# A change to a kernel

A Trainium2 kernel in Tile for eight cores. Each change is traced through the code before it is run; then its result is given, and at the end why.

## The inputs

From the reference program:

~~~python
D_MODEL = 1024
BATCH = 1
SEQ = 256
DEPTH = 1
HEAD_DIM = 64
FOX_HEADS = 8
NSA_HEADS = 8
NSA_KV_HEADS = 2
CMP_BLOCK = 32
CMP_STRIDE = 16
CMP_HIDDEN = 256
SLC_BLOCK = 64
SLC_TOPK = 16
WINDOW = 512
Q_BLOCK = 128
N_GROUPS = 4
EXPERTS_PER_GROUP = 4
N_EXPERTS = N_GROUPS * EXPERTS_PER_GROUP
TOP_K_IN_GROUP = 2
D_EXPERT = 512
RMS_EPS = 1e-6
NEG_INF = -1e30
FORCE_SCORE = 1e4
FOX_W = FOX_HEADS * HEAD_DIM
NSA_W = NSA_HEADS * HEAD_DIM
NSA_KV_W = NSA_KV_HEADS * HEAD_DIM
IN_COLS = (FOX_W, FOX_W, FOX_W, FOX_HEADS,
           NSA_W, NSA_KV_W, NSA_KV_W, NSA_KV_W, NSA_KV_W, NSA_KV_W, NSA_KV_W, 3 * NSA_HEADS,
           D_MODEL, D_MODEL)
D_IN = sum(IN_COLS)
kernel_name = "hybrid_fox_nsa_hiermoe_block"
~~~

The reference program's inputs, by name, type and shape, before any split over the cores:

~~~text
x: bfloat16 [1, 256, 1024]
norm_mix_g: bfloat16 [1, 1024]
w_in: bfloat16 [1, 1024, 4896]
b_forget: bfloat16 [1, 8]
fox_q_g: bfloat16 [1, 64]
fox_k_g: bfloat16 [1, 64]
nsa_q_g: bfloat16 [1, 64]
nsa_k_g: bfloat16 [1, 64]
cmp_k_w1: bfloat16 [1, 2048, 256]
cmp_k_w2: bfloat16 [1, 256, 64]
cmp_k_pos: bfloat16 [1, 32, 64]
cmp_v_w1: bfloat16 [1, 2048, 256]
cmp_v_w2: bfloat16 [1, 256, 64]
cmp_v_pos: bfloat16 [1, 32, 64]
w_fox_up: bfloat16 [1, 512, 1024]
w_nsa_up: bfloat16 [1, 512, 1024]
w_out: bfloat16 [1, 1024, 1024]
norm_ffn_g: bfloat16 [1, 1024]
w_group: bfloat16 [1, 1024, 4]
b_group: bfloat16 [1, 4]
w_router: bfloat16 [1, 1024, 16]
b_router: bfloat16 [1, 16]
w_gate: bfloat16 [1, 16, 1024, 512]
w_up: bfloat16 [1, 16, 1024, 512]
w_down: bfloat16 [1, 16, 512, 1024]
~~~

## The kernel

This version passes the check below.

~~~python
import numpy as np
import ml_dtypes
from concourse import mybir
import concourse.bass as bass
C8 = ("core_a", "core_b", "hbm")
BF = mybir.dt.bfloat16
F16 = mybir.dt.float16
F32 = mybir.dt.float32
F32R = mybir.dt.float32r
I32 = mybir.dt.int32
ALU = mybir.AluOpType
ACTF = mybir.ActivationFunctionType
AX = mybir.AxisListType
CAP = 64
GELU_C = 0.7978845608028654
def input_shard_spec():
    return {
        "w_fox_up": (None, None, C8),
        "w_nsa_up": (None, None, C8),
        "w_out": (None, None, C8),
        "cmp_k_w1": (None, "core_b", None),
        "cmp_v_w1": (None, "core_b", None),
        "cmp_k_pos": (None, "core_b", None),
        "cmp_v_pos": (None, "core_b", None),
        "norm_ffn_g": (None, C8),
        "w_group": (None, C8, None),
        "w_router": (None, C8, None),
        "b_forget": (None, C8),
    }
def make_consts():
    i = np.arange(128)
    iota = np.broadcast_to(np.arange(64.0), (128, 64))
    end = np.arange(16) * 16 + 31
    cm = [np.where(end[None, :] > (i[:, None] + 128 * t), -1e30, 0.0) for t in range(2)]
    valid = (i[:, None] >= 31).astype(float)
    c = np.concatenate([iota, cm[0], cm[1], valid, valid * 0], axis=1)
    slopes = 2.0 ** -(np.arange(8) + 1.0)
    al = slopes[:, None] * np.concatenate([np.arange(256), end])[None, :]
    return c.astype(ml_dtypes.bfloat16), al.astype(ml_dtypes.bfloat16)
def kernel(tc, ins, outs):
    nc = tc.nc
    with tc.tile_pool(name="sb", bufs=1) as sb, \
            tc.tile_pool(name="rot", bufs=2) as rot, \
            tc.tile_pool(name="psp", bufs=8, space=bass.MemoryType.PSUM) as psp, \
            tc.manual_schedule(engines={mybir.EngineType.PE, mybir.EngineType.DVE, mybir.EngineType.Activation, mybir.EngineType.Pool, mybir.EngineType.SP}):
        body(tc, nc, ins, outs[0], sb, rot, psp)
def body(tc, nc, ins, out, sb, rot, psp):
    V, A, G, T, SY = nc.vector, nc.scalar, nc.gpsimd, nc.tensor, nc.sync
    cb_np, al_np = make_consts()
    cb_dram = nc.inline_tensor(cb_np)
    al_dram = nc.inline_tensor(al_np.astype(np.float32))
    def S(shape, dt, name):
        return sb.tile(shape, dt, name=name)
    def P(shape, dt, name):
        return psp.tile(shape, dt, name=name, tag="ps")
    hall = S([128, 8, 64], F32, "hall")
    kall = [S([65, 8, 128], F32, f"kall{t}") for t in range(2)]
    vall = S([128, 8, 128], F16, "vall")
    oall = [S([128, 8, 128], F16, f"oall{t}") for t in range(2)]
    mall = [S([128, 8, 128], F16, f"mall{t}") for t in range(2)]
    xall2 = S([128, 2, 8, 128], F16, "xall")
    xall = [xall2[:, t] for t in range(2)]
    sall = S([128, 8, 2], F32, "sall")
    yall = [S([128, 8, 64], BF, f"yall{h}") for h in range(2)]
    wr = S([128, 8, 20], BF, "wr")
    rall = [S([128, 8, 128], BF, f"rall{t}") for t in range(2)]
    with tc.collective(replica_groups=[list(range(8))],
                       shared_outs=[wr[:], hall[:], kall[0][0:64], kall[1][0:64], vall[:], oall[0][:], oall[1][:], mall[0][:], mall[1][:], xall2[:], sall[:], yall[0][:], yall[1][:], rall[0][:], rall[1][:]],
                       sems=16) as cc:
        nsem = [0]
        def gather(dst, src, pattern="R p f -> S p R f", how="repeat"):
            s = cc.sems[nsem[0]]
            nsem[0] += 1
            inc = cc.remote_dma_broadcast_einops(dst, src, remote_sem=s, **{how: pattern})
            return s, inc, dst
        def arrive(h):
            cc.wait_inc(h[0], h[1], acquire=[h[2]])
        def after(a, b, sync=True):
            tc.add_manual_dep(a.ins, b.ins.name, mybir.DependencyInfo(mybir.DependencyClass.Sync if sync else mybir.DependencyClass.NoSync, mybir.DependencyReason.DATA), reason="order")
        xt = [S([128, 1024], BF, f"x{t}") for t in range(2)]
        stg0 = S([8, 128], BF, "stg0")
        SY.dma_start(out=xt[0][:], in_=ins["x"][0, 0:128, :])
        A.dma_start(out=stg0[:], in_=ins["norm_mix_g"][0].rearrange("(a p) -> a p", p=128))
        A.dma_start(out=xt[1][:], in_=ins["x"][0, 128:256, :])
        ones = S([128, 128], BF, "ones")
        V.memset(ones[:], 1.0)
        wb = S([128, 512], BF, "wb")
        V.memset(wb[:], 0.0)
        ident = S([128, 128], BF, "ident")
        G.affine_select(ident[:], ones[:], pattern=[[-1, 128]], compare_op=ALU.is_equal, fill=0.0, base=0, channel_multiplier=1)
        ident = ident[:]
        upper = S([128, 128], BF, "upper")
        G.affine_select(upper[:], ones[:], pattern=[[1, 128]], compare_op=ALU.is_ge, fill=0.0, base=0, channel_multiplier=-1)
        upper = upper[:]
        cstrict = S([128, 128], BF, "cstrict")
        G.affine_select(cstrict[:], ones[:], pattern=[[1, 128]], compare_op=ALU.is_ge, fill=0.0, base=-1, channel_multiplier=-1)
        cstrict = cstrict[:]
        mask = S([128, 128], BF, "mask")
        G.affine_select(mask[:], wb[:, 0:128], pattern=[[-1, 128]], compare_op=ALU.is_ge, fill=-1e30, base=0, channel_multiplier=1)
        mask = mask[:]
        mhalf = S([128, 4], F32, "mhalf")
        V.memset(mhalf[:], -0.5)
        dum = S([1, 2], F32, "dum")
        V.memset(dum[:], 0.0)
        stg = S([13, 128], BF, "stg")
        V.memset(stg[:], 0.0)
        keep = S([128, 1], F32, "keep")
        V.memset(keep[:], 1.0)
        onef = S([128, 128], F32, "onef")
        V.memset(onef[:], 1.0)
        qf = S([65, 256], F32, "qf")
        kf = S([65, 256], F32, "kf")
        qn = S([65, 256], F32, "qn")
        kcn = S([65, 16], F32, "kcn")
        hpart = S([128, 64], F32, "hpart")
        V.memset(qf[64:65, :], 1.0)
        V.memset(qn[64:65, :], 1.0)
        V.memset(hpart[:], 0.0)
        A.activation(dum[:], dum[:], ACTF.Softplus)
        idf = S([128, 128], F32, "idf")
        V.tensor_copy(idf[:], ident)
        idh = S([128, 128], F16, "idh")
        V.tensor_copy(idh[:], ident)
        pid = nc.partition_id()
        grp = pid // 4
        sub = pid % 4
        W = ins["w_in"][0].rearrange("(a p) f -> p a f", p=128)
        def rsq(dst, src):
            G.tensor_tensor(dst, src, mhalf[0:src.shape[0], 0:src.shape[1]], op=ALU.pow)
        half = pid % 2
        wA = S([128, 8, 192], BF, "wA")
        wB = S([128, 8, 196], BF, "wB")
        queue = []
        def load(dst, src, depth=3):
            d = SY.dma_start(out=dst, in_=src)
            if depth and len(queue) >= depth:
                after(d, queue[-depth])
            queue.append(d)
            return d
        def win(dst, off, n, depth=0):
            load(dst, W[:, :, bass.ds(off, n)], depth)
        win(wA[:, :, 0:64], pid * 64, 64)
        win(wA[:, :, 64:128], pid * 64 + 512, 64)
        win(wB[:, :, 68:132], 2312 + 128 * sub + 64 * grp, 64)
        win(wB[:, :, 132:164], 2056 + 64 * grp + 32 * half, 32)
        win(wB[:, :, 164:196], 2184 + 64 * grp + 32 * half, 32)
        win(wB[:, :, 0:64], pid * 64 + 1544, 64)
        win(wB[:, :, 64:65], pid + 1536, 1)
        win(wB[:, :, 65:68], pid * 3 + 2824, 3)
        w1 = S([128, 2, 4, 256], BF, "w1")
        for i, n in enumerate(("cmp_k_w1", "cmp_v_w1")):
            src = ins[n][0].rearrange("(j q d) h -> q d j h", j=4, q=4)[:, bass.ds(half * 32, 32)]
            for q in range(4):
                load(w1[32 * q:32 * q + 32, i], src[q], 0)
            if i == 0:
                win(wA[:, :, 128:192], pid * 64 + 1024, 64)
                wg2 = S([128, 8, 2, 128], BF, "wg2")
                win(wg2[:, :, 0, :], pid * 128 + 2848, 128)
        w2 = S([128, 2, 2, 64], BF, "w2")
        load(w2[:, 0], ins["cmp_k_w2"][0].rearrange("(j p) h -> p j h", p=128), 0)
        load(w2[:, 1], ins["cmp_v_w2"][0].rearrange("(j p) h -> p j h", p=128), 0)
        win(wg2[:, :, 1, :], pid * 128 + 3872, 128)
        cb = S([128, cb_np.shape[1]], BF, "cb")
        SY.dma_start(out=cb[:], in_=cb_dram[:, :])
        bfor = S([128, 1], BF, "bfor")
        G.dma_start(out=bfor[:], in_=ins["b_forget"][0].partition_broadcast(128))
        for i, n in enumerate(("cmp_k_pos", "cmp_v_pos")):
            G.dma_start(out=stg[4 * i:4 * i + 4, :].rearrange("j (q d) -> j q d", q=4), in_=ins[n][0].rearrange("(j q) d -> j q d", q=4)[:, :, bass.ds(half * 32, 32)])
        for r, n in ((8, "fox_q_g"), (9, "fox_k_g"), (10, "nsa_q_g"), (11, "nsa_k_g")):
            G.dma_start(out=stg[r:r + 1, 0:64], in_=ins[n][0:1, :])
        G.dma_start(out=stg[12:13, :], in_=ins["norm_ffn_g"][0:1, :])
        for t in range(2):
            G.dma_start(out=kall[t][64:65], in_=al_dram[bass.ds(pid, 1), 128 * t:128 * t + 128].unsqueeze(1).to_broadcast([1, 8, 128]))
        G.dma_start(out=kcn[64:65, :], in_=al_dram[bass.ds(pid, 1), 256:272])
        vld = S([128, 1], F32, "vld")
        bff = S([128, 1], F32, "bff")
        G.tensor_copy(bff[:], bfor[:])
        wup = S([128, 8, 128], BF, "wup")
        wge = S([128, 2, 8, 512], BF, "wge")
        wue = S([128, 2, 8, 512], BF, "wue")
        wde = S([128, 2, 4, 1024], BF, "wde")
        chunks = []
        for e in range(2):
            for h in range(2):
                for w, n in ((wge, "w_gate"), (wue, "w_up")):
                    for q in range(2):
                        o = slice(4 * h + 2 * q, 4 * h + 2 * q + 2)
                        chunks.append((w[:, e, o], ins[n][0, bass.ds(pid * 2 + e, 1)].rearrange("e (k p) f -> p (e k) f", p=128)[:, o]))
        for f in range(4):
            for e in range(2):
                    o = slice(f, f + 1)
                    chunks.append((wde[:, e, o], ins["w_down"][0, bass.ds(pid * 2 + e, 1)].rearrange("e (k p) f -> p (e k) f", p=128)[:, o]))
        def chunk(i, gate=None, part=None):
            w, src = chunks[i]
            if part is not None:
                w, src = w[:, part:part + 1], src[:, part:part + 1]
            d = load(w, src, 4)
            if gate is not None:
                after(d, gate)
        for i in range(2):
            chunk(i)
        ccm = [cb[:, 64:80], cb[:, 80:96]]
        TT = [slice(0, 128), slice(128, 256)]
        def warm(n):
            pw = P([128, 512], F32, "pw")
            for _ in range(n):
                T.matmul(pw[:], lhsT=wb[:, 0:128], rhs=wb[:], start=True, stop=True)
        tgrp = T.partition_id() // 4
        warm(3)
        ss = S([128, 3], F32, "ss")
        sqb = S([128, 2, 1024], BF, "sqb")
        V.scalar_tensor_tensor(sqb[:, 0], xt[0][:], 1.0, xt[0][:], op0=ALU.mult, op1=ALU.mult, accum_out=ss[:, 0:1])
        A.activation(sqb[:, 1, 0:512], xt[1][:, 0:512], ACTF.Square, accum_out=ss[:, 1:2])
        pst = P([128, 8], BF, "pst")
        px = [P([128, 2, 256], BF, f"px{i}") for i in range(4)]
        T.transpose(pst[:], stg0[:], ident[0:8, 0:8])
        for t in range(2):
            for k in range(8):
                T.transpose(px[k // 2][:, k % 2, TT[t]], xt[t][:, 128 * k:128 * k + 128], ident)
        warm(1)
        gm = S([128, 8], F32, "gm")
        V.tensor_copy(gm[:], pst[:])
        hh = [S([128, 256], F16, f"hh{k}") for k in range(8)]
        hl = [S([128, 256], F16, f"hl{k}") for k in range(8)]
        V.scalar_tensor_tensor(sqb[:, 1, 512:1024], xt[1][:, 512:1024], 1.0, xt[1][:, 512:1024], op0=ALU.mult, op1=ALU.mult, accum_out=ss[:, 2:3])
        mse = S([128, 2], F32, "mse")
        rs = S([128, 2], F32, "rs")
        epx = S([128, 2], F32, "epx")
        korder = (0, 2, 4, 6, 1, 3, 5, 7)
        def low(k):
            V.scalar_tensor_tensor(hl[k][:], px[k // 2][:, k % 2], gm[:, k:k + 1], hh[k][:], op0=ALU.mult, op1=ALU.subtract)
        for i in range(9):
            if i < 8:
                k = korder[i]
                A.activation(hh[k][:], px[k // 2][:, k % 2], ACTF.Copy, scale=gm[:, k:k + 1])
            if i:
                low(korder[i - 1])
        V.tensor_tensor(ss[:, 1:2], ss[:, 1:2], ss[:, 2:3], op=ALU.add)
        V.tensor_scalar(mse[:], ss[:, 0:2], 1.0 / 1024, 1e-6, op0=ALU.mult, op1=ALU.add)
        rsq(rs[:], mse[:])
        V.tensor_scalar(epx[:], mse[:], 1e-6, None, op0=ALU.mult)
        def proj(ps, w, c0, c1, split, apart=False):
            order = [(k, t) for k in range(8) for t in range(2)] if apart else [(k, t) for t in range(2) for k in range(8)]
            for k, t in order:
                o = ps[t][:, 0:c1 - c0]
                T.matmul(o, lhsT=hh[k][:, TT[t]], rhs=w[:, k, c0:c1], start=(k == 0), stop=(k == 7 and not split))
                if split:
                    T.matmul(o, lhsT=hl[k][:, TT[t]], rhs=w[:, k, c0:c1], start=False, stop=(k == 7))
        def tiles(ps, n):
            if isinstance(ps, list):
                return [(slice(t, t + 1), ps[t][:, 0:64 * n].rearrange("p (t a b) -> p t a b", t=1, a=n)) for t in range(2)]
            return [(slice(0, 2), ps[:, :, 0:64 * n].rearrange("p t (a b) -> p t a b", a=n))]
        def scaled(ps, n, ms, name):
            z = S([128, 2, n, 64], F32, name)
            for tt, v in tiles(ps, n):
                V.tensor_tensor(z[:, tt], v, ms[:, tt].unsqueeze(3).to_broadcast([128, tt.stop - tt.start, n, 64]), op=ALU.mult)
            return z
        def turned(z, n, name):
            tr = [P([64, 256], F32, f"{name}{i}") for i in range(n)]
            for i in range(n):
                for t in range(2):
                    T.transpose(tr[i][:, TT[t]], z[:, t, i, :], idf[:])
            return [x[:] for x in tr]
        v16 = S([128, 2, 3, 64], F16, "v16")
        fy = S([128, 2], F32, "fy")
        gts = S([128, 2, 3], F32, "gts")
        pA = [P([128, 128], F32, f"pA{t}") for t in range(2)]
        pAv = P([128, 2, 64], F32, "pAv")
        pKV = [P([128, 128], F32, f"pKV{t}") for t in range(2)]
        def step(ps, w, c0, c1, i):
            k = korder[i]
            for h in (hh, hl):
                for t in range(2):
                    T.matmul(ps[t][:, 0:c1 - c0], lhsT=h[k][:, TT[t]], rhs=w[:, k, c0:c1], start=(i == 0 and h is hh), stop=(i == 7 and h is hl))
        for i in range(4):
            step(pA, wA, 0, 128, i)
        for i in range(4):
            step(pA, wA, 0, 128, i + 4)
            step(pKV, wB, 68, 196, i)
        for i in range(4, 8):
            step(pKV, wB, 68, 196, i)
        sA = S([128, 2, 2, 64], F32, "sA")
        for t in range(2):
            A.activation(sA[:, t:t + 1], pA[t][:, 0:128].rearrange("p (t a b) -> p t a b", t=1, a=2), ACTF.Square)
        def scores(q, k, t, name, m=None):
            n = 15 if m is not None else 128 * (t + 1)
            ps_ = P([128, 256], F32, name)
            if isinstance(k, int):
                for i in range(t + 1):
                    T.matmul(ps_[:, TT[i]].unsqueeze(1), lhsT=q[:, TT[t]], rhs=kall[i][:, bass.ds(tgrp * 4 + k, 1), :], start=True, stop=(i < t))
            else:
                T.matmul(ps_[:, 0:n], lhsT=q[:, TT[t]], rhs=k[:, 0:n], start=True, stop=False)
            if m is None:
                T.matmul(ps_[:, n - 128:n], lhsT=ident, rhs=mask, start=False, stop=True)
            else:
                T.matmul(ps_[:, 0:n], lhsT=ident, rhs=m[:, 0:n], start=False, stop=True)
            return ps_, n
        def soft(sc, gate):
            ps_, n = sc
            mx = rot.tile([128, 1], F32, name="mx", tag="mx", bufs=8)
            V.reduce_max(mx[:], ps_[:, 0:n], axis=AX.X, negate=True)
            sm = rot.tile([128, 1], F32, name="sm", tag="sm", bufs=8)
            pe = rot.tile([128, 256], F16, name="pe", tag="pe", bufs=8)
            A.activation(pe[:, 0:n], ps_[:, 0:n], ACTF.Exp, bias=mx[:], accum_out=sm[:])
            return pe, sm, n, gate
        def diag(p):
            pe, sm, n, gate = p
            V.reciprocal(sm[:], sm[:])
            dg = rot.tile([128, 128], F16, name="dg", tag="dg", bufs=8)
            if gate is None:
                G.tensor_scalar(dg[:], idh[:], sm[:], None, op0=ALU.mult)
            else:
                V.tensor_scalar(dg[:], idh[:], sm[:], gate, op0=ALU.mult, op1=ALU.mult)
            return pe, dg, n
        def probs_t(p, name):
            pe, dg, n = p
            pt = P([128, 2, 128], F32, name)
            pts = rot.tile([128, 2, 128], F16, name="pts", tag="pts", bufs=8)
            if n < 128:
                T.matmul(pt[0:n, 0, :], lhsT=pe[:, 0:n], rhs=dg[:], start=True, stop=True)
                V.tensor_copy(pts[0:n, 0, :], pt[0:n, 0, :])
            else:
                for kt in range(n // 128):
                    T.matmul(pt[:, kt, :], lhsT=pe[:, 128 * kt:128 * kt + 128], rhs=dg[:], start=True, stop=True)
                A.activation(pts[:, 0:n // 128], pt[:, 0:n // 128], ACTF.Copy)
            return pts
        def pv(t, i, pts, lo, first, last):
            for kt in range(t + 1):
                T.matmul(po[t][lo:lo + 64, :], lhsT=v16[:, kt, i, :], rhs=pts[:, kt, :], start=(first and kt == 0), stop=(last and kt == t))
        sg = [S([128, 256], F32, f"sg{s}") for s in range(2)]
        def zgate(s):
            pg_ = P([128, 256], F32, f"zg{s}")
            for k in range(8):
                T.matmul(pg_[:], lhsT=wg2[:, k, s, :], rhs=hh[k][:], start=(k == 0), stop=(k == 7))
            return pg_
        def zsig(s, pg_):
            V.tensor_tensor(sg[s][:], pg_[:], rsB[:], op=ALU.mult)
            A.activation(sg[s][:], sg[s][:], ACTF.Tanh, scale=0.5)
        pst2 = P([128, 16], BF, "pst2")
        T.transpose(pst2[:, 0:13], stg[:], ident[0:13, 0:13])
        pQ = P([128, 2, 68], F32, "pQ")
        proj([pQ[:, t] for t in range(2)], wB, 0, 68, True)
        msA = S([128, 2, 2], F32, "msA")
        for t in range(2):
            V.reduce_sum(msA[:, t:t + 1], sA[:, t:t + 1], axis=AX.X)
        V.scalar_tensor_tensor(msA[:], msA[:], 1.0 / 64, epx[:].unsqueeze(2).to_broadcast([128, 2, 2]), op0=ALU.mult, op1=ALU.add)
        G.tensor_tensor(msA[:], msA[:], mhalf[:, 0:1].unsqueeze(1).to_broadcast([128, 2, 2]), op=ALU.pow)
        def sumsq(ps, name):
            m = S([128, 2, 1], F32, name)
            q = S([128, 2, 64], F32, name + "q")
            for t in range(2):
                A.activation(q[:, t], ps[t], ACTF.Square, accum_out=m[:, t])
            return m
        def norm(m):
            V.scalar_tensor_tensor(m[:, :, 0], m[:, :, 0], 1.0 / 64, epx[:], op0=ALU.mult, op1=ALU.add)
            rsq(m[:, :, 0], m[:, :, 0])
        msX = sumsq([p[:, 0:64] for p in pKV], "msX")
        zc = S([128, 2, 2, 4, 32], F32, "zc")
        for t in range(2):
            V.tensor_scalar(zc[:, t], pKV[t][:, 64:128].rearrange("p (a d) -> p a d", a=2).unsqueeze(2).to_broadcast([128, 2, 4, 32]), rs[:, t:t + 1], None, op0=ALU.mult)
        gcol = S([128, 13], F32, "gcol")
        V.tensor_copy(gcol[:], pst2[:, 0:13])
        V.tensor_scalar(gcol[0:64, 8:11:2], gcol[0:64, 8:11:2], 0.125, None, op0=ALU.mult)
        posT = gcol[:, 0:8]
        gffn = gcol[:, 12:13]
        ptc = P([128, 2, 256], F32, "ptc")
        for t in range(2):
            for i in range(2):
                T.transpose(ptc[:, i, TT[t]], zc[:, t, i].rearrange("p q d -> p (q d)"), idf[:])
        norm(msX)
        zA = scaled(pA, 2, msA, "zA")
        fT = turned(zA, 2, "trA")
        msQ = sumsq([pQ[:, t, 0:64] for t in range(2)], "msQ")
        for t in range(2):
            V.scalar_tensor_tensor(fy[:, t:t + 1], pQ[:, t, 64:65], rs[:, t:t + 1], bff[:], op0=ALU.mult, op1=ALU.add)
        for t in range(2):
            V.tensor_scalar(gts[:, t, :], pQ[:, t, 65:68], rs[:, t:t + 1], 0.5, op0=ALU.mult, op1=ALU.mult)
        nlf = S([128, 2], F32, "nlf")
        A.activation(nlf[:], fy[:], ACTF.Softplus, scale=-1.0)
        A.activation(gts[:], gts[:], ACTF.Tanh)
        zX = scaled(pKV, 1, msX, "zX")
        xT = turned(zX, 1, "trX")
        norm(msQ)
        nls = S([128, 2, 2], F16, "nls")
        V.tensor_copy(nls[:, 0], nlf[:])
        V.tensor_tensor(nls[:, 1], nlf[:], nls[:, 0], op=ALU.subtract)
        ck = S([128, 2, 15, 4], F32, "ck")
        ch = S([128, 2, 15, 4], F16, "ch")
        cl = S([128, 15, 4], F16, "cl")
        later = (pid // 2) % 2
        pcv = ptc[:].rearrange("p v (n j q) -> p v n j q", j=4, q=4)
        for q in range(4):
            o = slice(32 * q, 32 * q + 32)
            V.tensor_tensor(ck[o], pcv[o, :, bass.ds(later, 15), :, q], posT[o].rearrange("p (a b) -> p a b", a=2).unsqueeze(2).to_broadcast([32, 2, 15, 4]), op=ALU.add)
        kts = [S([64, 128], F32, f"kts{t}") for t in range(2)]
        kg = []
        def send_k(t):
            if t == 0:
                kc_ = V.tensor_scalar(kts[t][:], xT[0][:, TT[t]], gcol[0:64, 11:12], None, op0=ALU.mult)
            else:
                kc_ = A.activation(kts[t][:], xT[0][:, TT[t]], ACTF.Copy, scale=gcol[0:64, 11:12])
            kg.append(gather(kall[t][0:64], kts[t][:]))
            return kc_
        after(load(wup[0:64], ins["w_fox_up"][0].rearrange("(r p) f -> p r f", p=64), 0), send_k(0))
        V.tensor_copy(ch[:], ck[:])
        V.tensor_tensor(cl[:], ck[:, 0], ch[:, 0], op=ALU.subtract)
        A.activation(kf[0:64, :], fT[1], ACTF.Copy, scale=gcol[0:64, 9:10])
        pc = P([1, 256], F32, "pc")
        for i in range(2):
            T.matmul(pc[:, 0:128], lhsT=nls[:, i, 0:1], rhs=upper, start=(i == 0), stop=(i == 1))
        for i in range(2):
            T.matmul(pc[:, 128:256], lhsT=nls[:, i, 0:1], rhs=ones[:], start=(i == 0), stop=False)
            T.matmul(pc[:, 128:256], lhsT=nls[:, i, 1:2], rhs=upper, start=False, stop=(i == 1))
        A.activation(kf[64:65, :], pc[:], ACTF.Copy)
        V.tensor_scalar(qf[0:64, :], fT[0], gcol[0:64, 8:9], None, op0=ALU.mult)
        proj([pAv[:, t] for t in range(2)], wA, 128, 192, False)
        pch = P([128, 2, 2, 16], F32, "pch")
        for kv_ in range(2):
            for c in range(2):
                ps_ = (ch[:, 0], cl[:]) if kv_ == 0 else (ch[:, 1],)
                for j in range(4):
                    for i, h in enumerate(ps_):
                        T.matmul(pch[:, kv_, c, 0:15], lhsT=w1[:, kv_, j, 128 * c:128 * c + 128], rhs=h[:, :, j], start=(j == 0 and i == 0), stop=(j == 3 and i == len(ps_) - 1))
        A.activation(hpart[:].rearrange("p (a b c) -> p a b c", a=2, b=2)[:, :, :, 0:15], pch[:, :, :, 0:15], ACTF.Copy)
        hg = gather(hall[:], hpart[:])
        send_k(1)
        zQ = scaled(pQ, 1, msQ, "zQ")
        qT = turned(zQ, 1, "trQ")
        V.tensor_scalar(qn[0:64, :], qT[0], gcol[0:64, 10:11], None, op0=ALU.mult)
        dR = S([128, 2, 128], F32, "dR")
        for t in range(2):
            V.tensor_scalar(dR[:, t], idf[:], rs[:, t:t + 1], None, op0=ALU.mult)
        vsend = S([128, 2, 64], F16, "vsend")
        for t in range(2):
            vc_ = A.activation(vsend[:, t], pKV[t][:, 0:64], ACTF.Copy, scale=rs[:, t:t + 1])
        vg = gather(vall[:], vsend[:].rearrange("p a b -> p (a b)"))
        G.tensor_copy(vld[:], cb[:, 96:97])
        brt = S([128, 20], BF, "brt")
        load(brt[:, 0:4], ins["b_group"][0].partition_broadcast(128), 0)
        load(brt[:, 4:20], ins["b_router"][0].partition_broadcast(128), 0)
        wrs = S([128, 20], BF, "wrs")
        load(wrs[:, 0:4], ins["w_group"][0], 0)
        load(wrs[:, 4:20], ins["w_router"][0], 0)
        after(load(wup[64:128], ins["w_nsa_up"][0].rearrange("(r p) f -> p r f", p=64), 0), vc_)
        wo = S([128, 8, 128], BF, "wo")
        wod = load(wo[:], ins["w_out"][0].rearrange("(r p) f -> p r f", p=128), 0)
        after(wod, vc_)
        for i in range(2, 8):
            chunk(i)
        chunk(8, None, 0)
        sf = [scores(qf, kf, t, f"sf{t}") for t in range(2)]
        for t in range(2):
            A.activation(v16[:, t, 0, :], pAv[:, t, :], ACTF.Copy, scale=rs[:, t:t + 1])
        V.tensor_scalar(gts[:], gts[:], 0.5, 0.5, op0=ALU.mult, op1=ALU.add)
        V.tensor_tensor(gts[:, 0, 0:1], gts[:, 0, 0:1], vld[:], op=ALU.mult)
        ef = [soft(sf[t], None) for t in range(2)]
        arrive(kg[0])
        s10 = scores(qn, 0, 0, "ss0")
        s20 = scores(qn, 2, 0, "sw0")
        prb = P([128, 256], F32, "prb")
        for t in range(2):
            T.matmul(prb[:, TT[t]], lhsT=onef[:], rhs=dR[:, t], start=True, stop=True)
        arrive(hg)
        g0 = zgate(0)
        rsB = S([128, 256], F32, "rsB")
        g1 = P([128, 256], F32, "zg1")
        def zpart(a, b):
            for k in range(a, b):
                T.matmul(g1[:], lhsT=wg2[:, k, 1, :], rhs=hh[k][:], start=(k == 0), stop=(k == 7))
        hs = S([128, 64], F32, "hs")
        V.tensor_reduce(hs[:], hall[:, bass.ds(grp * 4, 4), :].rearrange("p r f -> p f r"), axis=AX.X, op=ALU.add)
        h2_ = S([128, 64], F32, "h2_")
        V.scalar_tensor_tensor(h2_[:], hs[:], 0.044715, hs[:], op0=ALU.mult, op1=ALU.mult)
        V.scalar_tensor_tensor(h2_[:], h2_[:], 1.0, hs[:], op0=ALU.add, op1=ALU.mult)
        A.activation(h2_[:], h2_[:], ACTF.Tanh, scale=GELU_C)
        df = [diag(e) for e in ef]
        A.activation(rsB[:], prb[:], ACTF.Copy)
        ge = S([128, 64], F32, "ge")
        V.scalar_tensor_tensor(ge[:], h2_[:], 1.0, hs[:], op0=ALU.add, op1=ALU.mult)
        geh = S([128, 2, 2, 16], F16, "geh")
        gel = S([128, 2, 16], F16, "gel")
        ge4 = ge[:].rearrange("p (a b c) -> p a b c", a=2, b=2)
        V.tensor_scalar(geh[:], ge4, 0.5, None, op0=ALU.mult)
        V.scalar_tensor_tensor(gel[:], ge4[:, 0], 0.5, geh[:, 0], op0=ALU.mult, op1=ALU.subtract)
        pkc = P([16, 2, 64], F32, "pkc")
        for c in range(2):
            T.matmul(pkc[0:15, 0], lhsT=geh[:, 0, c, 0:15], rhs=w2[:, 0, c, :], start=(c == 0), stop=False)
            T.matmul(pkc[0:15, 0], lhsT=gel[:, c, 0:15], rhs=w2[:, 0, c, :], start=False, stop=(c == 1))
        for c in range(2):
            T.matmul(pkc[0:15, 1], lhsT=geh[:, 1, c, 0:15], rhs=w2[:, 1, c, :], start=(c == 0), stop=(c == 1))
        skc = S([16, 64], F32, "skc")
        rkc = S([16, 1], F32, "rkc")
        e10 = soft(s10, gts[:, 0, 1:2])
        A.activation(skc[0:15, :], pkc[0:15, 0], ACTF.Square, accum_out=rkc[0:15, :])
        e20 = soft(s20, gts[:, 0, 2:3])
        V.tensor_scalar(rkc[0:15, :], rkc[0:15, :], 1.0 / 64, 1e-6, op0=ALU.mult, op1=ALU.add)
        rsq(rkc[0:15, :], rkc[0:15, :])
        kc0 = S([16, 64], F32, "kc0")
        vc16 = S([16, 64], F16, "vc16")
        V.tensor_copy(kc0[0:15, :], pkc[0:15, 0])
        V.tensor_copy(vc16[0:15, :], pkc[0:15, 1])
        arrive(kg[1])
        s11 = scores(qn, 0, 1, "ss1")
        s21 = scores(qn, 2, 1, "sw1")
        zpart(0, 2)
        d10 = diag(e10)
        dk = S([16, 16], F32, "dk")
        V.tensor_scalar(dk[0:15, 0:15], idf[0:15, 0:15], rkc[0:15, :], None, op0=ALU.mult)
        e11 = soft(s11, gts[:, 1, 1:2])
        pkt = P([64, 16], F32, "pkt")
        T.matmul(pkt[:, 0:15], lhsT=kc0[0:15, :], rhs=dk[0:15, 0:15], start=True, stop=True)
        V.tensor_scalar(kcn[0:64, 0:15], pkt[:, 0:15], gcol[0:64, 11:12], None, op0=ALU.mult)
        zpart(2, 4)
        d20 = diag(e20)
        e21 = soft(s21, gts[:, 1, 2:3])
        psc = P([128, 2, 16], F32, "psc")
        for t in range(2):
            T.matmul(psc[:, t, 0:15], lhsT=qn[:, TT[t]], rhs=kcn[:, 0:15], start=True, stop=False)
            T.matmul(psc[:, t, 0:15], lhsT=ident, rhs=ccm[t][:, 0:15], start=False, stop=True)
        mx3 = S([128, 2], F32, "mx3")
        V.reduce_max(mx3[:], psc[:, :, 0:15], axis=AX.X, negate=True)
        pe3 = S([128, 2, 16], F16, "pe3")
        sm3 = S([128, 2], F32, "sm3")
        for t in range(2):
            A.activation(pe3[:, t, 0:15], psc[:, t, 0:15], ACTF.Exp, bias=mx3[:, t:t + 1], accum_out=sm3[:, t:t + 1])
        pts10 = probs_t(d10, "pt10")
        pts20 = probs_t(d20, "pt20")
        ptf = [probs_t(df[t], f"ptf{t}") for t in range(2)]
        zpart(4, 6)
        d11 = diag(e11)
        pts11 = probs_t(d11, "pt11")
        d21 = diag(e21)
        pts21 = probs_t(d21, "pt21")
        zpart(6, 8)
        V.reciprocal(sm3[:], sm3[:])
        dg3 = S([128, 2, 128], F16, "dg3")
        for t in range(2):
            V.tensor_scalar(dg3[:, t], idh[:], sm3[:, t:t + 1], gts[:, t, 0:1], op0=ALU.mult, op1=ALU.mult)
        pt3 = P([16, 2, 128], F32, "pt3")
        pts3 = S([16, 2, 128], F16, "pts3")
        for t in range(2):
            T.matmul(pt3[0:15, t, :], lhsT=pe3[:, t, 0:15], rhs=dg3[:, t], start=True, stop=True)
        A.activation(pts3[0:15], pt3[0:15], ACTF.Copy)
        arrive(vg)
        G.tensor_copy(v16[:, :, 1:3, :], vall[:, bass.ds(grp * 4 + 1, 2, 2), :].rearrange("p s (t d) -> p t s d", t=2))
        zsig(0, g0)
        zsig(1, g1)
        po = [P([128, 128], F32, f"po{t}") for t in range(2)]
        for t in range(2):
            pv(t, 0, ptf[t], 0, True, True)
        pv(0, 1, pts10, 64, True, False)
        pv(0, 2, pts20, 64, False, False)
        o16 = [S([128, 128], F16, f"o16{t}") for t in range(2)]
        oh = []
        def last(t):
            T.matmul(po[t][64:128, :], lhsT=vc16[0:15, :], rhs=pts3[0:15, t, :], start=False, stop=True)
            oc = V.tensor_scalar(o16[t][:], po[t][:], 0.5, None, op0=ALU.mult)
            oh.append(gather(oall[t][:], o16[t][:]))
            return oc
        last(0)
        pv(1, 1, pts11, 64, True, False)
        pv(1, 2, pts21, 64, False, False)
        oc = last(1)
        wh = gather(wr[:], wrs[:])
        xc = S([128, 2, 128], BF, "xc")
        for t in range(2):
            G.tensor_copy(xc[:, t], xt[t][:, bass.ds(pid * 128, 128)])
        brf = S([128, 20], F32, "brf")
        G.tensor_copy(brf[:], brt[:])
        iotaf = S([128, 64], F16, "iotaf")
        G.tensor_copy(iotaf[:], cb[:, 0:64])
        chunk(9, oc)
        chunk(10, oc)
        warm(2)
        mix = [S([128, 128], F16, f"mix{t}") for t in range(2)]
        mh = []
        for t in range(2):
            arrive(oh[t])
            pa = P([128, 128], F32, f"pa{t}")
            pb = P([128, 128], F32, f"pb{t}")
            for r in range(8):
                T.matmul(pa[:], lhsT=wup[0:64, r, :], rhs=oall[t][0:64, r, :], start=(r == 0), stop=(r == 7))
                T.matmul(pb[:], lhsT=wup[64:128, r, :], rhs=oall[t][64:128, r, :], start=(r == 0), stop=(r == 7))
            m1 = rot.tile([128, 128], F32, name="m1", tag="m1")
            m2 = rot.tile([128, 128], F32, name="m2", tag="m2")
            V.scalar_tensor_tensor(m1[:], sg[0][:, TT[t]], 1.0, pa[:], op0=ALU.add, op1=ALU.mult)
            V.scalar_tensor_tensor(m2[:], sg[1][:, TT[t]], 1.0, pb[:], op0=ALU.add, op1=ALU.mult)
            mc = V.tensor_tensor(mix[t][:], m1[:], m2[:], op=ALU.add)
            mh.append(gather(mall[t][:], mix[t][:]))
        chunk(11, mc)
        chunk(8, mc, 1)
        warm(3)
        x1 = S([128, 2, 128], F32, "x1")
        s1 = S([128, 2], F32, "s1")
        xg = [S([128, 128], F16, f"xg{t}") for t in range(2)]
        xh = []
        xgc = []
        pK = [P([128, 128], F32, f"pK{t}") for t in range(2)]
        pT = [P([128, 128], F32, f"pT{t}") for t in range(2)]
        for t in range(2):
            T.matmul(pK[t][:], lhsT=ident, rhs=xc[:, t, :], start=True, stop=False)
            T.matmul(pT[t][:], lhsT=xc[:, t, :], rhs=ident, start=True, stop=False)
        def do_k(t):
            for r in range(8):
                T.matmul(pK[t][:], lhsT=mall[t][:, r, :], rhs=wo[:, r, :], start=False, stop=(r == 7))
        def keep_x1(t):
            A.activation(x1[:, t, :], pK[t][:], ACTF.Copy)
        x1s = [S([128, 128], BF, f"x1s{t}") for t in range(2)]
        pss = P([128, 2], F32, "pss")
        def do_t(t):
            for r in range(8):
                T.matmul(pT[t][:], lhsT=wo[:, r, :], rhs=mall[t][:, r, :], start=False, stop=(r == 7))
        def send_x(t):
            xgc.append(V.tensor_scalar(xg[t][:], pT[t][:], gffn, None, op0=ALU.mult))
            xh.append(gather(xall[t][:], xg[t][:]))
        def square(t):
            A.activation(x1s[t][:], pT[t][:], ACTF.Square)
            T.matmul(pss[:, t:t + 1], lhsT=x1s[t][:], rhs=ones[:, 0:1], start=True, stop=True)
        arrive(mh[0])
        do_t(0)
        send_x(0)
        arrive(mh[1])
        do_t(1)
        square(0)
        square(1)
        A.activation(s1[:], pss[:], ACTF.Copy)
        sh = gather(sall[:], s1[:])
        send_x(1)
        for i in range(12, 24):
            chunk(i, xgc[1])
        warm(3)
        arrive(wh)
        plg = P([128, 2, 32], F32, "plg")
        xtk = [S([128, 8, 128], F16, f"xtk{t}") for t in range(2)]
        ptk = [P([128, 8, 128], F16, f"ptk{t}") for t in range(2)]
        arrive(xh[0])
        for r in range(8):
            T.matmul(plg[:, 0, 0:20], lhsT=xall[0][:, r, :], rhs=wr[:, r, :], start=(r == 0), stop=(r == 7))
        for r in range(8):
            T.transpose(ptk[0][:, r, :], xall[0][:, r, :], idh[:])
        arrive(xh[1])
        for r in range(8):
            T.matmul(plg[:, 1, 0:20], lhsT=xall[1][:, r, :], rhs=wr[:, r, :], start=(r == 0), stop=(r == 7))
        for r in range(8):
            T.transpose(ptk[1][:, r, :], xall[1][:, r, :], idh[:])
        arrive(sh)
        rt = S([128, 2], F32, "rt")
        V.tensor_reduce(rt[:], sall[:].rearrange("p r f -> p f r"), axis=AX.X, op=ALU.add)
        V.tensor_scalar(rt[:], rt[:], 1.0 / 1024, 1e-6, op0=ALU.mult, op1=ALU.add)
        rsq(rt[:], rt[:])
        A.activation(xtk[0][:], ptk[0][:], ACTF.Copy, scale=rt[:, 0:1])
        lg = S([128, 2, 20], F32, "lg")
        for t in range(2):
            V.scalar_tensor_tensor(lg[:, t], plg[:, t, 0:20], rt[:, t:t + 1], brf[:], op0=ALU.mult, op1=ALU.add)
        A.activation(xtk[1][:], ptk[1][:], ACTF.Copy, scale=rt[:, 1:2])
        gmx = S([128, 2], F32, "gmx")
        V.reduce_max(gmx[:], lg[:, :, 0:4], axis=AX.X)
        gof = S([128, 2, 4], F32, "gof")
        V.tensor_tensor(gof[:], lg[:, :, 0:4], gmx[:].unsqueeze(2).to_broadcast([128, 2, 4]), op=ALU.is_lt)
        elm = S([128, 2, 16], F32, "elm")
        V.scalar_tensor_tensor(elm[:].rearrange("p t (g e) -> p t g e", g=4), gof[:].unsqueeze(3).to_broadcast([128, 2, 4, 4]), -1e30,
                               lg[:, :, 4:20].rearrange("p t (g e) -> p t g e", g=4), op0=ALU.mult, op1=ALU.add)
        m8 = S([128, 2, 8], F32, "m8")
        for t in range(2):
            V.max(m8[:, t], elm[:, t])
        sel = S([128, 2, 16], BF, "sel")
        V.tensor_tensor(sel[:], elm[:], m8[:, :, 1:2].to_broadcast([128, 2, 16]), op=ALU.is_ge)
        for t in range(2):
            do_k(t)
        warm(1)
        ppos = P([128, 3, 16], F32, "ppos")
        T.matmul(ppos[:, 0, :], lhsT=cstrict, rhs=sel[:, 0], start=True, stop=True)
        T.matmul(ppos[:, 1, :], lhsT=ones[:], rhs=sel[:, 0], start=True, stop=False)
        T.matmul(ppos[:, 1, :], lhsT=cstrict, rhs=sel[:, 1], start=False, stop=True)
        warm(2)
        nsl = S([128, 2, 16], F32, "nsl")
        V.tensor_scalar(nsl[:], sel[:], -1000.0, 1000.0, op0=ALU.mult, op1=ALU.add)
        pown = S([128, 2, 2], F32, "pown")
        V.tensor_tensor(pown[:], nsl[:, :, bass.ds(pid * 2, 2)], ppos[:, 0:2, bass.ds(pid * 2, 2)], op=ALU.add)
        dsp = S([128, 2, 2, 64], F16, "dsp")
        V.tensor_tensor(dsp[:].rearrange("p a b c -> p (a b) c"), iotaf[:].unsqueeze(1).to_broadcast([128, 4, 64]),
                        pown[:].rearrange("p a b -> p (a b)").unsqueeze(2).to_broadcast([128, 4, 64]), op=ALU.is_equal)
        wt = S([128, 2, 16], F32, "wt")
        V.tensor_tensor(wt[:], elm[:], m8[:, :, 0:1].to_broadcast([128, 2, 16]), op=ALU.subtract)
        A.activation(wt[:], wt[:], ACTF.Exp)
        gsub = S([128, 2, 4], F32, "gsub")
        V.tensor_tensor(gsub[:], lg[:, :, 0:4], gmx[:].unsqueeze(2).to_broadcast([128, 2, 4]), op=ALU.subtract)
        A.activation(gsub[:], gsub[:], ACTF.Exp)
        xd = S([128, 8, 128], BF, "xd")
        pxd = [P([128, n, 128], F32, f"pxd{n}{i}") for i, n in enumerate((2, 2, 2, 2))]
        for i, (r0, r1) in enumerate(((0, 2), (2, 4), (4, 6), (6, 8))):
            for r in range(r0, r1):
                for t in range(2):
                    T.matmul(pxd[i][:, r - r0, :], lhsT=xtk[t][:, r, :], rhs=dsp[:, t].rearrange("p a b -> p (a b)"), start=(t == 0), stop=(t == 1))
            if i % 2:
                A.activation(xd[:, r0:r1], pxd[i][:], ACTF.Copy)
            else:
                V.tensor_copy(xd[:, r0:r1], pxd[i][:])
        pcnt = P([128, 16], F32, "pcnt")
        for t in range(2):
            T.matmul(pcnt[:], lhsT=ones[:], rhs=sel[:, t], start=(t == 0), stop=(t == 1))
        most = S([128, 1], F32, "most")
        V.reduce_max(most[:], pcnt[:], axis=AX.X)
        mosti = S([128, 1], I32, "mosti")
        V.tensor_copy(mosti[:], most[:])
        den = S([128, 2, 2], F32, "den")
        V.reduce_sum(den[:, :, 0:1], gsub[:], axis=AX.X)
        V.tensor_tensor(den[:, :, 1:2], m8[:, :, 1:2], m8[:, :, 0:1], op=ALU.subtract)
        A.activation(den[:, :, 1:2], den[:, :, 1:2], ACTF.Exp)
        V.tensor_scalar(den[:, :, 1:2], den[:, :, 1:2], 1.0, None, op0=ALU.add)
        V.tensor_tensor(den[:, :, 0:1], den[:, :, 0:1], den[:, :, 1:2], op=ALU.mult)
        for t in range(2):
            keep_x1(t)
        V.reciprocal(den[:, :, 0:1], den[:, :, 0:1])
        V.tensor_tensor(wt[:], wt[:], sel[:], op=ALU.mult)
        wth = S([128, 2, 16], F16, "wth")
        V.tensor_tensor(wth[:], wt[:], den[:, :, 0:1].to_broadcast([128, 2, 16]), op=ALU.mult)
        wown = S([128, 2, 2], F16, "wown")
        V.tensor_copy(wown[:], wth[:, :, bass.ds(pid * 2, 2)])
        posm = S([128, 2, 16], F16, "posm")
        V.tensor_tensor(posm[:], nsl[:], ppos[:, 0:2, :], op=ALU.add)
        dw = S([128, 2, 16, 64], F16, "dw")
        def dwm(t, a):
            r = slice(8 * a, 8 * a + 8)
            V.tensor_tensor(dw[:, t, r], iotaf[:].unsqueeze(1).to_broadcast([128, 8, 64]), posm[:, t, r].unsqueeze(2).to_broadcast([128, 8, 64]), op=ALU.is_equal)
        hid = S([128, 2, 4, 64], BF, "hid")
        for e in range(2):
            pg = P([128, 4, 64], F32, f"pg{e}")
            pu = [P([128, 2, 64], F32, f"pu{e}{i}") for i in range(2)]
            th = rot.tile([128, 4, 64], F32, name="th", tag="th")
            for f, k in [(f, k) for h in range(2) for f in range(4) for k in range(4 * h, 4 * h + 4)] if e == 0 else [(f, k) for f in range(4) for k in range(8)]:
                    first, final = (f + k == 0, f + k == 10) if e == 0 else (k == 0, k == 7)
                    T.matmul(pg[:, f, :], lhsT=wge[:, e, k, 128 * f:128 * f + 128], rhs=xd[:, k, 64 * e:64 * e + 64], start=first, stop=final)
            if e == 0:
                fullest = nc.values_load(mosti[0:1, 0:1], min_val=0, max_val=256)
            A.activation(th[:], pg[:], ACTF.Tanh, scale=0.5)
            V.scalar_tensor_tensor(th[:], th[:], 1.0, pg[:], op0=ALU.add, op1=ALU.mult)
            for i in range(2):
                for f in range(2 * i, 2 * i + 2):
                    for k in range(8):
                        T.matmul(pu[i][:, f % 2, :], lhsT=wue[:, e, k, 128 * f:128 * f + 128], rhs=xd[:, k, 64 * e:64 * e + 64], start=(k == 0), stop=(k == 7))
                V.scalar_tensor_tensor(hid[:, e, 2 * i:2 * i + 2], th[:, 2 * i:2 * i + 2], 0.5, pu[i][:], op0=ALU.mult, op1=ALU.mult)
            if e == 0:
                dwm(0, 0)
        pws = P([128, 2], F32, "pws")
        for t in range(2):
            T.matmul(pws[:], lhsT=dsp[:, t].rearrange("p a b -> p (a b)"), rhs=wown[:, t, :], start=(t == 0), stop=(t == 1))
        dwt = S([128, 8, 256], F16, "dwt")
        def turn_dw(t, h):
            pdw = P([128, 4, 128], F16, f"pdw{t}{h}")
            for r in range(4 * h, 4 * h + 4):
                T.transpose(pdw[:, r % 4, :], dw[:, t, 2 * r:2 * r + 2, :].rearrange("p a b -> p (a b)"), idh[:])
            if t == 0:
                A.activation(dwt[:, 4 * h:4 * h + 4, TT[t]], pdw[:], ACTF.Copy)
            else:
                V.tensor_copy(dwt[:, 4 * h:4 * h + 4, TT[t]], pdw[:])
        with tc.If(fullest > CAP):
            every_expert(tc, nc, ins, pid, S, P, rt, wth, xall2, x1, keep, ident)
        wsl = S([128, 1], F32, "wsl")
        for e in range(2):
            V.tensor_copy(wsl[64 * e:64 * e + 64, :], pws[64 * e:64 * e + 64, e:e + 1])
        dwm(0, 1)
        dwm(1, 0)
        ysb = [S([128, 8, 64], BF, f"ysb{h}") for h in range(2)]
        yh = []
        py = [P([128, 256], F32, f"py{h}") for h in range(4)]
        for fs in (range(3), range(3, 4)):
            for half_ in range(2):
                for f in fs:
                    for b in range(2):
                        for e in range(2):
                            T.matmul(py[2 * half_ + b][64 * e:64 * e + 64, :].rearrange("p (a b) -> p a b", a=4), lhsT=hid[:, e, f, :],
                                     rhs=wde[:, e, f, :].rearrange("p (s h c) -> p h s c", h=2, c=64)[:, half_, 4 * b:4 * b + 4, :], start=(f == 0), stop=(f == 3))
        for h in range(4):
            src, dst = py[h][:].rearrange("p (a b) -> p a b", a=4), ysb[h // 2][:, 4 * (h % 2):4 * (h % 2) + 4]
            if h % 2 == 0:
                A.activation(dst, src, ACTF.Copy, scale=wsl[:])
            else:
                V.tensor_scalar(dst, src, wsl[:], None, op0=ALU.mult)
            if h % 2:
                yh.append(gather(yall[h // 2][:], ysb[h // 2][:], "R p S f -> S p R f", "rearrange"))
        dwm(1, 1)
        for t in range(2):
            for h in range(2):
                turn_dw(t, h)
        pr = [[P([128, 64], F32, f"pr{t}{h}") for h in range(2)] for t in range(2)]
        res = [S([128, 128], BF, f"res{t}") for t in range(2)]
        rh = []
        for t in range(2):
            for h in range(2):
                if t == 0:
                    arrive(yh[h])
                o = slice(64 * h, 64 * h + 64)
                for r in range(8):
                    T.matmul(pr[t][h][:], lhsT=dwt[:, r, TT[t]], rhs=yall[h][:, r, :], start=(r == 0), stop=(r == 7))
                V.scalar_tensor_tensor(res[t][:, o], pr[t][h][:], keep[:], x1[:, t, o], op0=ALU.mult, op1=ALU.add)
            rh.append(gather(rall[t][:], res[t][:]))
        for t in range(2):
            arrive(rh[t])
            SY.dma_start(out=out[0, 128 * t:128 * t + 128, :], in_=rall[t][:].rearrange("p r f -> p (r f)"))
def every_expert(tc, nc, ins, pid, S, P, rt, wth, xall, x1, keep, ident):
    V, A, T, SY = nc.vector, nc.scalar, nc.tensor, nc.sync
    wg = S([128, 8, 512], BF, "wgF")
    wu = S([128, 8, 512], BF, "wuF")
    wd = S([128, 4, 128], BF, "wdF")
    x = S([128, 8, 128], F16, "xF")
    r = S([128, 1], F32, "rF")
    rw = S([128, 1], F32, "rwF")
    g = S([128, 512], F32, "gF")
    u = S([128, 512], F32, "uF")
    th = S([128, 512], F32, "thF")
    hd = S([128, 512], BF, "hdF")
    ht = S([128, 4, 128], BF, "htF")
    pg = P([128, 512], F32, "pgF")
    pu = P([128, 512], F32, "puF")
    pt = P([128, 4, 128], BF, "ptF")
    py = P([128, 128], F32, "pyF")
    V.memset(keep[:], 0.0)
    with tc.For_i(0, 32, 1) as i:
        e, t = i // 2, i % 2
        SY.dma_start(out=wg[:], in_=ins["w_gate"][0, bass.ds(e, 1)].rearrange("e (k p) f -> p (e k) f", p=128))
        SY.dma_start(out=wu[:], in_=ins["w_up"][0, bass.ds(e, 1)].rearrange("e (k p) f -> p (e k) f", p=128))
        SY.dma_start(out=wd[:], in_=ins["w_down"][0, bass.ds(e, 1), :, bass.ds(pid * 128, 128)].rearrange("e (k p) f -> p (e k) f", p=128))
        V.tensor_copy(x[:], xall[:, bass.ds(t, 1)].rearrange("p t k c -> p (t k) c"))
        V.tensor_copy(r[:], rt[:, bass.ds(t, 1)])
        V.tensor_tensor(rw[:], r[:], wth[:, bass.ds(t, 1), bass.ds(e, 1)].rearrange("p t e -> p (t e)"), op=ALU.mult)
        for ps, w in ((pg, wg), (pu, wu)):
            for k in range(8):
                T.matmul(ps[:], lhsT=x[:, k, :], rhs=w[:, k, :], start=(k == 0), stop=(k == 7))
        V.tensor_scalar(g[:], pg[:], r[:], None, op0=ALU.mult)
        V.tensor_scalar(u[:], pu[:], rw[:], None, op0=ALU.mult)
        A.activation(th[:], g[:], ACTF.Tanh, scale=0.5)
        V.scalar_tensor_tensor(th[:], th[:], 1.0, g[:], op0=ALU.add, op1=ALU.mult)
        V.scalar_tensor_tensor(hd[:], th[:], 0.5, u[:], op0=ALU.mult, op1=ALU.mult)
        for f in range(4):
            T.transpose(pt[:, f, :], hd[:, 128 * f:128 * f + 128], ident)
        A.activation(ht[:], pt[:], ACTF.Copy)
        for f in range(4):
            T.matmul(py[:], lhsT=ht[:, f, :], rhs=wd[:, f, :], start=(f == 0), stop=(f == 3))
        o = x1[:, bass.ds(t, 1), :].rearrange("p t c -> p (t c)")
        V.tensor_tensor(o, py[:], o, op=ALU.add)
~~~

## The check

Each version is built for the chip and then run in the instruction-level simulator with its race detector on. The run must end, and the outputs must be finite and agree with the reference within bounds. A version can fail by a data race, a semaphore race, a deadlock, NaN or inf, wrong values, a read of memory that it has not written, or a refusal by the build. The simulator fills memory that was never written with NaN and refuses most reads of bytes that still belong to an earlier tile. Tile gives a tile its slot at its first write; tiles of one tag take their slots in the order in which the code first writes them, while other ready work may be reordered; a deadlock over slots is found when the kernel is built.

## Change 1, to the kernel above

~~~diff
--- before.py
+++ after.py
@@ -95,6 +95,8 @@
         cstrict = S([128, 128], BF, "cstrict")
         G.affine_select(cstrict[:], ones[:], pattern=[[1, 128]], compare_op=ALU.is_ge, fill=0.0, base=-1, channel_multiplier=-1)
         cstrict = cstrict[:]
+        cpos = S([128, 128], BF, "cpos")
+        G.affine_select(cpos[:], cstrict, pattern=[[1, 128]], compare_op=ALU.not_equal, fill=-1000.0, base=0, channel_multiplier=-1)
         mask = S([128, 128], BF, "mask")
         G.affine_select(mask[:], wb[:, 0:128], pattern=[[-1, 128]], compare_op=ALU.is_ge, fill=-1e30, base=0, channel_multiplier=1)
         mask = mask[:]
@@ -568,7 +570,7 @@
         brf = S([128, 20], F32, "brf")
         G.tensor_copy(brf[:], brt[:])
         iotaf = S([128, 64], F16, "iotaf")
-        G.tensor_copy(iotaf[:], cb[:, 0:64])
+        G.tensor_scalar(iotaf[:], cb[:, 0:64], -1000.0, None, op0=ALU.add)
         chunk(9, oc)
         chunk(10, oc)
         warm(2)
@@ -669,17 +671,13 @@
             do_k(t)
         warm(1)
         ppos = P([128, 3, 16], F32, "ppos")
-        T.matmul(ppos[:, 0, :], lhsT=cstrict, rhs=sel[:, 0], start=True, stop=True)
+        T.matmul(ppos[:, 0, :], lhsT=cpos[:], rhs=sel[:, 0], start=True, stop=True)
         T.matmul(ppos[:, 1, :], lhsT=ones[:], rhs=sel[:, 0], start=True, stop=False)
-        T.matmul(ppos[:, 1, :], lhsT=cstrict, rhs=sel[:, 1], start=False, stop=True)
+        T.matmul(ppos[:, 1, :], lhsT=cpos[:], rhs=sel[:, 1], start=False, stop=True)
         warm(2)
-        nsl = S([128, 2, 16], F32, "nsl")
-        V.tensor_scalar(nsl[:], sel[:], -1000.0, 1000.0, op0=ALU.mult, op1=ALU.add)
-        pown = S([128, 2, 2], F32, "pown")
-        V.tensor_tensor(pown[:], nsl[:, :, bass.ds(pid * 2, 2)], ppos[:, 0:2, bass.ds(pid * 2, 2)], op=ALU.add)
         dsp = S([128, 2, 2, 64], F16, "dsp")
-        V.tensor_tensor(dsp[:].rearrange("p a b c -> p (a b) c"), iotaf[:].unsqueeze(1).to_broadcast([128, 4, 64]),
-                        pown[:].rearrange("p a b -> p (a b)").unsqueeze(2).to_broadcast([128, 4, 64]), op=ALU.is_equal)
+        V.tensor_tensor(dsp[:], iotaf[:].unsqueeze(1).unsqueeze(1).to_broadcast([128, 2, 2, 64]),
+                        ppos[:, 0:2, bass.ds(pid * 2, 2)].unsqueeze(3).to_broadcast([128, 2, 2, 64]), op=ALU.is_equal)
         wt = S([128, 2, 16], F32, "wt")
         V.tensor_tensor(wt[:], elm[:], m8[:, :, 0:1].to_broadcast([128, 2, 16]), op=ALU.subtract)
         A.activation(wt[:], wt[:], ACTF.Exp)
@@ -707,22 +705,23 @@
         V.reduce_sum(den[:, :, 0:1], gsub[:], axis=AX.X)
         V.tensor_tensor(den[:, :, 1:2], m8[:, :, 1:2], m8[:, :, 0:1], op=ALU.subtract)
         A.activation(den[:, :, 1:2], den[:, :, 1:2], ACTF.Exp)
-        V.tensor_scalar(den[:, :, 1:2], den[:, :, 1:2], 1.0, None, op0=ALU.add)
-        V.tensor_tensor(den[:, :, 0:1], den[:, :, 0:1], den[:, :, 1:2], op=ALU.mult)
         for t in range(2):
             keep_x1(t)
-        V.reciprocal(den[:, :, 0:1], den[:, :, 0:1])
-        V.tensor_tensor(wt[:], wt[:], sel[:], op=ALU.mult)
+        G.tensor_scalar(den[:, :, 1:2], den[:, :, 1:2], 1.0, None, op0=ALU.add)
+        G.tensor_tensor(den[:, :, 0:1], den[:, :, 0:1], den[:, :, 1:2], op=ALU.mult)
+        G.tensor_tensor(wt[:], wt[:], sel[:], op=ALU.mult)
         wth = S([128, 2, 16], F16, "wth")
-        V.tensor_tensor(wth[:], wt[:], den[:, :, 0:1].to_broadcast([128, 2, 16]), op=ALU.mult)
+        G.tensor_tensor(wth[:], wt[:], den[:, :, 0:1].to_broadcast([128, 2, 16]), op=ALU.divide)
         wown = S([128, 2, 2], F16, "wown")
-        V.tensor_copy(wown[:], wth[:, :, bass.ds(pid * 2, 2)])
+        G.tensor_copy(wown[:], wth[:, :, bass.ds(pid * 2, 2)])
         posm = S([128, 2, 16], F16, "posm")
-        V.tensor_tensor(posm[:], nsl[:], ppos[:, 0:2, :], op=ALU.add)
+        V.tensor_copy(posm[:], ppos[:, 0:2, :])
         dw = S([128, 2, 16, 64], F16, "dw")
         def dwm(t, a):
             r = slice(8 * a, 8 * a + 8)
             V.tensor_tensor(dw[:, t, r], iotaf[:].unsqueeze(1).to_broadcast([128, 8, 64]), posm[:, t, r].unsqueeze(2).to_broadcast([128, 8, 64]), op=ALU.is_equal)
+        dwm(0, 0)
+        dwm(0, 1)
         hid = S([128, 2, 4, 64], BF, "hid")
         for e in range(2):
             pg = P([128, 4, 64], F32, f"pg{e}")
@@ -740,8 +739,6 @@
                     for k in range(8):
                         T.matmul(pu[i][:, f % 2, :], lhsT=wue[:, e, k, 128 * f:128 * f + 128], rhs=xd[:, k, 64 * e:64 * e + 64], start=(k == 0), stop=(k == 7))
                 V.scalar_tensor_tensor(hid[:, e, 2 * i:2 * i + 2], th[:, 2 * i:2 * i + 2], 0.5, pu[i][:], op0=ALU.mult, op1=ALU.mult)
-            if e == 0:
-                dwm(0, 0)
         pws = P([128, 2], F32, "pws")
         for t in range(2):
             T.matmul(pws[:], lhsT=dsp[:, t].rearrange("p a b -> p (a b)"), rhs=wown[:, t, :], start=(t == 0), stop=(t == 1))
@@ -750,7 +747,7 @@
             pdw = P([128, 4, 128], F16, f"pdw{t}{h}")
             for r in range(4 * h, 4 * h + 4):
                 T.transpose(pdw[:, r % 4, :], dw[:, t, 2 * r:2 * r + 2, :].rearrange("p a b -> p (a b)"), idh[:])
-            if t == 0:
+            if h == 0:
                 A.activation(dwt[:, 4 * h:4 * h + 4, TT[t]], pdw[:], ACTF.Copy)
             else:
                 V.tensor_copy(dwt[:, 4 * h:4 * h + 4, TT[t]], pdw[:])
@@ -759,8 +756,8 @@
         wsl = S([128, 1], F32, "wsl")
         for e in range(2):
             V.tensor_copy(wsl[64 * e:64 * e + 64, :], pws[64 * e:64 * e + 64, e:e + 1])
-        dwm(0, 1)
         dwm(1, 0)
+        dwm(1, 1)
         ysb = [S([128, 8, 64], BF, f"ysb{h}") for h in range(2)]
         yh = []
         py = [P([128, 256], F32, f"py{h}") for h in range(4)]
@@ -779,7 +776,6 @@
                 V.tensor_scalar(dst, src, wsl[:], None, op0=ALU.mult)
             if h % 2:
                 yh.append(gather(yall[h // 2][:], ysb[h // 2][:], "R p S f -> S p R f", "rearrange"))
-        dwm(1, 1)
         for t in range(2):
             for h in range(2):
                 turn_dw(t, h)
~~~

### Trace

1. The diff, hunk by hunk.
 - `cpos`: a new [128,128] bf16 SBUF tile, written by an `affine_select` on Pool that reads `cstrict`.
 - `iotaf`: the copy becomes `G.tensor_scalar` adding -1000, bf16 in, f16 out.
 - `ppos`: two matmuls take `cpos` for `cstrict`. `nsl` and `pown` go. `dsp` compares `iotaf` with `ppos` in PSUM directly.
 - The `den`/`wt`/`wth`/`wown` chain moves from Vector to Pool; `reciprocal` and multiply become `ALU.divide`.
 - `posm` becomes a copy of `ppos[:, 0:2, :]`.
 - Three of the four `dwm` calls move earlier; `dwm(1, 0)` stays.
 - `turn_dw` picks its evacuation engine by `h` instead of `t`.

2. What does `cpos` hold? `cstrict[p,f]` is 1 where f-p-1 >= 0, so p < f. The new select tests f-p with `not_equal`, keeps `cstrict` off the diagonal and puts -1000 on it. 1000 is 250*4, and 250 fits in 8 significant bits, so bf16 holds it exactly. Row 0: f=0 is -1000, f=1..127 are 1. Row 64: f<64 is 0, f=64 is -1000, later ones 1. Row 127: only f=127 is nonzero.

3. Could Pool read `cstrict` stale when building `cpos`? The name has been rebound to `cstrict[:]`, a view of the same tile. Both instructions treat all 128 partitions at identical positions, and Tile tracks the read after the write and supplies the semaphore. The first matmul use of `cpos[:]` is a tracked read as well. The tile is written in full.

4. Does the position encoding agree? For token f of tile 0, `ppos[:,0,e]` is the count of selected earlier tokens, less 1000 if f itself is selected. For tile 1, `ones` adds tile 0's total and `cpos` does the rest. Example: the third token selected for an expert gives 2-1000 = -998. `iotaf` now runs from -1000 to -937, integers below 2048 in magnitude and exact in f16, so index 2 matches. An unselected token has a value from 0 to 255, never equal to a negative iota. A selected token at position 64 gives -936 and matches nothing, as 64 matched nothing before. Integer sums in fp32 are exact, and `posm` in f16 holds -1000..255 exactly. The old and new encodings select the same slots.

5. Does any other reader of `iotaf` or `nsl` keep the old convention? `iotaf` is read by `dsp` and by `dwm`; both now compare against the shifted value. `nsl` was read by `pown` and `posm`, both rewritten. `cb[:, 0:64]` itself is untouched, and the 64 values are exact in bf16.

6. Are the accumulation bits in `ppos` still sound? Group 0 writes columns 0..15 and stops. Group 1 starts on columns 16..31; its `start=True` clears the bank's bits, not data, as the Trainium skill's PSUM page states. Group 0 receives no further matmul, so its data remain. Only the stationary operand changed, and its dtype matches `sel`.

7. Is the new `dsp` operand legal? The output is [128,2,2,64]. The PSUM input has free steps 16, 1 and 0 with counts 2, 2 and 64: three free dimensions. The passing `ck` instruction has three that cannot merge either (`posT` with steps 4, 0, 1 and counts 2, 15, 4), so this count fits the instruction. There is one PSUM input only, at fp32; the other is SBUF, within the rule on that page that Vector may take one tensor from PSUM. The offset `pid*2` reaches at most 14, and 14+2 = 16 is in bounds. Columns 0..31 of `ppos` are written; the third row is never read. Flattening `dsp` in the later matmuls is unchanged.

8. Does Vector reading `ppos` collide with PE or another engine in the bank? The earliest read waits on the last `ppos` matmul through Tile. `warm(2)` writes another tile, hence another bank. The later `posm` copy is on Vector also, and the slot is released after it.

9. Are the Pool operations legal? `den`, `wt`, `sel`, `wth` and `wown` are all SBUF tiles, so the ban on Pool touching PSUM does not bite. `pow` is already used on Pool; `divide` is new there, and the Trainium skill does not say which ALU operations Pool's tensor_tensor accepts. No printed line refuses it. `den[:, :, 0:1]` is a sum of exponentials with maximum term 1, multiplied by 1+exp(...), so it is at least 1: no division by zero. `wt/den` equals the former product up to rounding.

10. Is the order across the moved chain kept? Vector writes `den` column 0, Activation's Exp writes column 1 and `wt`, then Pool reads them. All are tracked tiles, and each partition stays with its own Pool core. `wown` takes `wth` on Pool at the same partitions; its PE reader for `pws` and the `every_expert` reader of `wth` are tracked. Pool's `pid` offset has precedent in the `xc` copy.

11. Could the moved `dwm` calls read or write too early? `posm` is written on Vector just before `dwm(0, 0)` and `dwm(0, 1)`; `iotaf` long before. The later pair fills `dw[:, 1]` before any `turn_dw`. All four (t, a) pairs occur exactly once: 16 rows for each t. The `If` does not read `dw`.

12. Could the engine swap in `turn_dw` or the Vector order make a slot cycle? Every `pdw` still has one reader: Activation for (0,0) and (1,0), Vector for (0,1) and (1,1). The four cover all rows of `dwt`. The new early `dwm` work needs only `ppos` and `iotaf`, not any later PE output, so Vector passes it and then serves `th` and `hid`. The PSUM first-write order is unaltered: `ppos`, the `pw` of `warm(2)`, `pxd`, `pcnt`, `pg0` and on. After the yall sends Vector goes to the `pdw` copies in PE order, so PE's waits for banks resolve.

13. Space: `cpos` adds 256 bytes per partition and `nsl` (128) and `pown` (16) leave, a net 112 bytes before padding.

14. The encoding is exact, every moved read has its writer ahead of it under a tracked dependency, and no slot cycle appears. The riskiest new access is the `dsp` read of `ppos` through a three-dimensional broadcast pattern at a register offset, closed by the one-PSUM-input rule and the same dimension count in `ck`. The remaining doubt is acceptance of `divide` on Pool. The forecast is a pass.

Verdict before the run: it passes the check (chance of passing: 82 in 100).

### Result

The version was refused by the build.

~~~text
AssertionError: tensor_tensor on nc.gpsimd: divide with in0 dt.float32, in1 dt.float32 and out dt.float16 has no Pool-engine datapath: with a floating-point out the Pool engine runs only pow, or add, subtract and mult on floating-point inputs (neuron-cc: NCC_IBIR766 "the Pool engine only supports pow/add/subtract/mult for float TensorTensor", or NCC_IXCG966 / NCC_IXCG083 when in0 is a 32- or 64-bit integer); use nc.vector.tensor_tensor
~~~

## Trying a fix

The message refuses a Pool `tensor_tensor` whose op is divide, with in0 float32, in1 float32 and out float16. That is the new `wth` line: `wt` and `den` are F32, `wth` is F16. For a floating-point out, Pool runs only pow, add, subtract and mult. Step 9 saw that `divide` was new there and left its acceptance open. The change folded `V.reciprocal` and a multiply into that one op. Its other Pool `tensor_tensor` lines are mult on floating-point inputs, and no other divide is printed. A repair has to supply 1/den without a Pool divide. `V.reciprocal` on `den[:, :, 0:1]`, placed after its Pool product, restores the base's form, and the scaling stays on Pool as mult. Moving the whole `wth` op to Vector would undo more of the change.

~~~diff
--- before.py
+++ after.py
@@ -710,7 +710,8 @@
         G.tensor_scalar(den[:, :, 1:2], den[:, :, 1:2], 1.0, None, op0=ALU.add)
         G.tensor_tensor(den[:, :, 0:1], den[:, :, 0:1], den[:, :, 1:2], op=ALU.mult)
+        V.reciprocal(den[:, :, 0:1], den[:, :, 0:1])
         G.tensor_tensor(wt[:], wt[:], sel[:], op=ALU.mult)
         wth = S([128, 2, 16], F16, "wth")
-        G.tensor_tensor(wth[:], wt[:], den[:, :, 0:1].to_broadcast([128, 2, 16]), op=ALU.divide)
+        G.tensor_tensor(wth[:], wt[:], den[:, :, 0:1].to_broadcast([128, 2, 16]), op=ALU.mult)
         wown = S([128, 2, 2], F16, "wown")
         G.tensor_copy(wown[:], wth[:, :, bass.ds(pid * 2, 2)])
~~~

Mult on float32 inputs is in Pool's list, and the reciprocal with the multiply is the base's arithmetic. Tile tracks `den` from Pool to Vector and back. Vector's new wait ends in Activation's Exp, which needs no later Vector work, so no cycle appears. No tile is added. The remaining risk is a second fault behind the refusal, in the `wown` copy at a `pid` offset on Pool or in the moved `dwm` calls; both look sound. Chance of passing: 86 in 100.

The patched version passed the check.

The patch cures the fault for the check: the Pool divide is gone and the build, race detector and value comparison passed; it was not run on a chip. It gives up one part of the change: the reciprocal is back on Vector, which waits for Pool's `den` product before `posm` and the early `dwm` calls, and Pool waits for it. Doing the whole scaling on Vector after Pool's products was another place to mend.

## Why change 1 failed

The rule that decides comes from the message: with a floating-point output, Pool's `tensor_tensor` runs only pow, or add, subtract and mult on floating-point inputs. Before the change these lines were protected because the reciprocal and the multiply ran on Vector, and the kernel's Pool `tensor_tensor` calls used only `ALU.pow`.

On a chip. The build refuses this version, so no program exists and nothing reaches a chip.

The trace in hindsight. Step 9 went wrong. It wrote "No printed line refuses it" of `divide`: it marked the right instruction, then took the absence of a refusal for permission. Step 14 left the same point as "the remaining doubt" and forecast a pass.

The printed passing code gave a signal. Its Pool `tensor_tensor` calls, in `rsq` and on `msA`, use only `ALU.pow`, with -0.5 from `mhalf`. The normalisation stayed on Vector as `V.reciprocal` and a multiply. That pattern does not state the rule, and mult was as untried as divide in a Pool `tensor_tensor`; the run of the patched version shows that mult is accepted there.

The deciding steps on the encoding and the `dsp` operand, 4 and 7, hold, and the patched version keeps those lines and passed.

To carry over. When elementwise work moves from Vector to Pool, check each `tensor_tensor` operation and output dtype against what Pool accepts: by the message, for a floating-point output only pow, or add, subtract and mult on floating-point inputs, so a divide with such an output cannot be a Pool `tensor_tensor`; it can become, for example, a reciprocal on Vector and a mult on Pool.
